# A change to a kernel

A Trainium2 kernel in Tile. Each change is traced through the code before it is run; then its result is given, and at the end why.

## The inputs

From the reference program:

~~~python
D_MODEL = 1024
BATCH = 1
SEQ = 256
DEPTH = 2
HEAD_DIM = 64
D_RNN = D_MODEL // 2
H_RNN = D_RNN // HEAD_DIM
RNN_BLOCK = D_RNN // H_RNN
CONV_W = 4
RG_C = 8.0
H_FOX = (D_MODEL // 2) // HEAD_DIM
FOX_W = H_FOX * HEAD_DIM
H_SB = D_MODEL // HEAD_DIM
SB_W = H_SB * HEAD_DIM
D_FF = 11 * D_MODEL // 4
Q_BLOCK = 128
RMS_EPS = 1e-6
N_EVEN = (DEPTH + 1) // 2
N_ODD = DEPTH // 2
HY_IN = 2 * D_RNN + 3 * FOX_W + H_FOX
HY_MIX = D_RNN + FOX_W
GRID_W = 64
CTX_LEN = 256
A_HEADS = 8
A_KV_HEADS = 2
A_WINDOW = 128
A_BLOCK = 128
B_HEADS = 8
NA_ROWS = 8
NA_COLS = 16
QA_W = A_HEADS * HEAD_DIM
KVA_W = A_KV_HEADS * HEAD_DIM
QKVB_W = B_HEADS * HEAD_DIM
EVEN_SPLITS = (QA_W, QA_W + KVA_W, QA_W + 2 * KVA_W, QA_W + 2 * KVA_W + QKVB_W, QA_W + 2 * KVA_W + 2 * QKVB_W)
EVEN_IN = QA_W + 2 * KVA_W + 3 * QKVB_W
EVEN_OUT = (A_HEADS + B_HEADS) * HEAD_DIM
C_HEADS = 16
C_Q_RANK = 384
C_KV_RANK = 256
C_NOPE = 64
C_ROPE = 32
C_V = 64
C_IN = C_Q_RANK + C_KV_RANK + C_ROPE
def setup_inputs(seed=0):
    out = dict(first_inputs(seed))
    for name, value in second_inputs(seed + 1).items():
        if name != "x":
            out[name + "_2"] = value
    return out
def setup_inputs(seed=0):
    import zlib
    import numpy as np
    out = dict(_drawn_inputs(seed))
    spreads = {}
    factors = {'rg_conv_b': 2.921,
     'rg_gate_b': 8.0,
     'fox_qk_norm': 4.707,
     'norm_mix_2': 8.0,
     'a_q_norm_2': 8.0,
     'a_k_norm_2': 8.0,
     'a_sink_2': 8.0,
     'b_q_norm_2': 8.0,
     'b_k_norm_2': 8.0,
     'b_rpb_2': 8.0,
     'o_qa_norm_2': 8.0,
     'o_kva_norm_2': 7.807,
     'o_qn_nope_2': 8.0,
     'o_qn_rope_2': 8.0,
     'o_kn_nope_2': 8.0,
     'o_kn_rope_2': 8.0}
    for name, (base, spread) in spreads.items():
        noise = np.random.default_rng([zlib.crc32(name.encode()), seed]).standard_normal(out[name].shape)
        drawn = base * np.exp(spread * noise) if base else spread * noise
        out[name] = jnp.asarray(drawn.astype(out[name].dtype))
    for name, factor in factors.items():
        out[name] = (out[name] * factor).astype(out[name].dtype)
    return out
~~~

## The kernel

This version passes the check below. Parts that the changes do not touch are left out, as marked.

~~~python
from contextlib import ExitStack, nullcontext
import numpy as np
import concourse.bass as bass
import concourse.tile as tile
from concourse import mybir
F32 = mybir.dt.float32
F32R = mybir.dt.float32r
I32 = mybir.dt.int32
AF = mybir.ActivationFunctionType
ALU = mybir.AluOpType
AX = mybir.AxisListType
PSUM = bass.MemoryType.PSUM
P = 128
D = 1024
T = 256
FF = 2816
UNIT = 1024
# ... lines 18 to 22 left out
def _pack_a(w, blocks, groups):
    v = w.reshape(-1, P, w.shape[1])
    parts = []
    for n0, nw in blocks:
        k0 = 0
# ... lines 28 to 37 left out
    for _, nw in blocks:
# ... lines 39 to 83 left out
def _const_table():
    cols, at = [], {}
    def put(name, a):
        at[name] = sum(x.shape[1] for x in cols), a.shape[1]
# ... lines 88 to 99 left out
    for t in range(2):
        pos = t * P + p
        row, col = pos // 64, pos % 64
        for nm, hd in (("a", 32), ("m", 16)):
# ... lines 104 to 112 left out
def _small_tables(i):
# ... lines 114 to 122 left out
    def row(name, a):
        a = np.asarray(a, np.float32).reshape(1, -1)
        _ROWS[name] = sum(x.shape[1] for x in rows), a.shape[1]
        rows.append(a)
# ... lines 127 to 152 left out
    c0 = np.clip(c - 8, 0, 48)
# ... lines 154 to 208 left out
class _Kernel:
    def __init__(self, ctx, tc, aps, stages=None, dump=None):
        self.ctx, self.tc, self.nc, self.aps = ctx, tc, tc.nc, aps
# ... lines 212 to 218 left out
    def pool(self, stack, name, bufs=1, **kw):
        return stack.enter_context(self.tc.tile_pool(name=name, bufs=bufs, reuse_waits="tile", **kw))
# ... lines 221 to 226 left out
    def row(self, name):
        o, n = _ROWS[name]
        return self.rows[:, o : o + n]
    def bank(self, tag="mm"):
        return self.ps.tile([P, 512], F32, tag=tag, name=f"{self.phase}_{tag}", bufs=2 if tag == "tr" else 6)
    def evac(self, dst, src):
        self.flip ^= 1
        if self.flip:
            self.nc.scalar.copy(dst, src)
        else:
            self.nc.vector.tensor_copy(dst, src)
    def split(self, hi, lo, src):
        self.last_hi = self.nc.scalar.copy(hi, src)
        self.last_lo = self.nc.vector.tensor_tensor(lo, src, hi.bitcast(F32), ALU.subtract)
    def rsqrt(self, ss, n, scale, eps):
        v = self.sm.tile([P, 16], F32, tag="rs_v", name="rs_v")[:, :n]
        self.nc.vector.tensor_scalar(v, ss, scale, eps, ALU.mult, ALU.add)
        return self.rsqrt_of(v, n)
    def rsqrt_of(self, v, n):
# ... lines 246 to 255 left out
        for _ in range(1 if self.logs else 3):
# ... lines 257 to 260 left out
    def use_logs(self):
        self.logs = True
        with self.tc.issue_after(self.silu.ins) if self.silu is not None else nullcontext():
            self.nc.scalar.preload_act_table_set("natural_log_exp_and_others")
    def bcast_row(self, src, tag="bc", pool=None, bufs=1):
        t = (pool or self.bc).tile([P, D], F32, tag=tag, name=tag, bufs=bufs)
        self.nc.gpsimd.dma_start(t[:], src.broadcast_to([P, D]))
        return t
    def weights(self, stack, name, raws, slots, ahead, stages):
        self.raws, self.slots, self.ahead = raws, slots, ahead
# ... lines 271 to 277 stand in the diff
            name, off, kc, n = self.plan[k]
            raw = self.wp.tile([P, UNIT], F32, tag=f"raw{k % self.raws}", name="raw")
            self.nc.sync.dma_start(raw[:, : kc * n], self.aps[name][:, off : off + kc * n])
            self.raw.append(raw)
    def splits(self, upto):
        while len(self.units) < min(len(self.plan), self.freed + self.slots, upto):
            self.loads()
            k = len(self.units)
            _, _, kc, n = self.plan[k]
# ... lines 287 to 293 stand in the diff
        assert self.plan[self.taken] == (name, off, kc, n), (self.plan[self.taken], (name, off, kc, n))
        self.taken += 1
        self.splits(self.taken + self.ahead)
        return tuple(x.rearrange("p (k n) -> p k n", k=kc) for x in self.units[self.taken - 1])
    def free(self, units):
        self.freed += units
    def mm3(self, out, s, m, first, last):
# ... lines 301 to 303 left out
        self.last_mm = nc.tensor.matmul(out, s[0], m[1], start=False, stop=last)
    def mms(self, out, x, t, k0, w, first, last):
# ... lines 306 to 308 left out
        for kc in range(n):
            s = [h[:, k0 + kc, t * P : (t + 1) * P] for h in x]
            self.mm3(out, s, [h[:, kc, :] for h in w], first and kc == 0, last and kc == n - 1)
    def lin_a(self, name, off, blocks, groups, x, toks, consume, head=0, tail=0, each=None):
        for bi, (_, nw) in enumerate(blocks):
            tt = list(toks(bi) if callable(toks) else toks)
            ps = {t: self.bank() for t in tt}
            units, k0 = [], 0
            for g in groups:
                units.append((off, k0, g))
                off += g * nw
                k0 += g
            nu = len(units)
            lead = head if bi == 0 else 0
            cut = nu - tail if bi == len(blocks) - 1 else nu
            runs = [units[:lead]] if lead else []
            runs += [[u] for u in units[lead:cut]]
            if cut < nu:
                runs.append(units[max(cut, lead) :])
            for run in runs:
                w = [self.wload(name, o, g, nw) for o, _, g in run]
                if each:
                    each(bi, self.last_lo)
                with ExitStack() as order:
                    for t in tt:
                        for (_, k, g), ww in zip(run, w):
                            self.mms(ps[t][:, :nw], x, t, k, ww, k == 0, k + g == k0)
                        if t == tt[-1]:
                            self.free(len(run))
                        if run[-1] is units[-1]:
                            consume(bi, t, ps[t])
                        if len(run) > 1:
                            order.enter_context(self.tc.issue_after(self.last_mm.ins))
        return off
    def lin_k(self, name, x, consume):
        ps = [[self.bank() for _ in range(2)] for _ in range(2)]
# ... lines 345 to 353 left out
    def unit_b(self, name, u, x, nt):
        w = [self.wload(name, (2 * u + i) * UNIT, 4, 256) for i in range(2)]
        if nt == 256:
            b = self.bank()
            outs = [b[:, :256], b[:, 256:]]
        else:
            outs = [self.bank()[:, :], self.bank()[:, :]]
        for c in range(2):
            for kc in range(8):
                s = [h[:, kc % 4, c * P : (c + 1) * P] for h in w[kc // 4]]
                self.mm3(outs[c], s, [h[:, kc, :nt] for h in x], kc == 0, kc == 7)
                if c and kc % 4 == 3:
                    self.free(1)
        return b if nt == 256 else outs
    def head_b(self, name, pairs, x, tiles=2):
        ws = [[self.wload(name, (4 * u + k) * UNIT, 4, 256) for k in range(4)] for u in range(pairs)]
        for t in range(tiles):
            for u in range(pairs):
                b = self.bank()
# ... lines 373 to 376 left out
                    self.free(4)
                yield t, u, b
    def norms(self, xs, mods, dst):
        with ExitStack() as st:
            pool = self.nrm or self.pool(st, "nrm")
# ... lines 382 to 395 stand in the diff
            c = slice(512 * i, 512 * i + 512)
            ins = nc.vector.scalar_tensor_tensor(y[:, c], xt[:, c], r, gain[:, c], ALU.mult, ALU.mult)
# ... lines 398 to 403 stand in the diff
            b = self.bank("tr")
            for j in range(n):
                self.nc.tensor.transpose(b[:, j * P : (j + 1) * P], y[:, (h + j) * P : (h + j + 1) * P], self.cst("ident"))
            src = b[:, : n * P].rearrange("p (k n) -> p k n", k=n)
            self.split(dst[0][:, h : h + n, c0 : c0 + P], dst[1][:, h : h + n, c0 : c0 + P], src)
    def act_pair(self, pool, chunks, nt, tag):
        return [pool.tile([P, chunks, nt], F32R, tag=f"{tag}{s}", name=f"{tag}{s}") for s in "hl"]
    def head_rstd(self, src, nh, hd, mult=1.0):
        sq = self.wk.tile([P, 512], F32, tag="sq", name="sq")
        self.nc.scalar.activation(sq[:, : nh * hd], src, AF.Square)
        ss = self.sm.tile([P, 16], F32, tag="hss", name="hss")
        self.nc.vector.tensor_reduce(
            ss[:, :nh], sq[:, : nh * hd].rearrange("p (h d) -> p h d", h=nh), AX.X, ALU.add
        )
        f = 1.0 / (mult * mult)
        return self.rsqrt(ss[:, :nh], nh, f / hd, EPS * f)
    def scale_heads(self, dst, src, r, nh, hd):
        self.nc.vector.tensor_tensor(
            dst, src.rearrange("p (h d) -> p h d", h=nh), r.unsqueeze(2).to_broadcast([P, nh, hd]), ALU.mult
        )
    def softmax(self, srcs, n, masks=None, scale=1.0, sink=None):
        nc, g = self.nc, len(srcs)
        m = self.sm.tile([P, 4], F32, tag="sm_m", name="sm_m")[:, :g]
        z = self.sm.tile([P, 4], F32, tag="sm_z", name="sm_z")[:, :g]
        p = self.at.tile([P, 2, self.pn], F32, tag="p", name="p", bufs=self.pbufs)
        if masks is not None:
            s = p
            for i in range(g):
                nc.vector.tensor_tensor_reduce(
                    s[:, i, :n], srcs[i], masks[i], 1.0, -3e38, ALU.add, ALU.max, accum_out=m[:, i : i + 1]
                )
            srcs = [s[:, i, :n] for i in range(g)]
        else:
            for i in range(g):
                nc.vector.tensor_reduce(m[:, i : i + 1], srcs[i], AX.X, ALU.max)
        if sink is not None:
            nc.vector.tensor_tensor(m, m, sink.to_broadcast([P, g]), ALU.max)
        nm = self.sm.tile([P, 4], F32, tag="sm_n", name="sm_n")[:, :g]
        nc.vector.tensor_scalar(nm, m, -scale, None, ALU.mult)
        for i in range(g):
            nc.scalar.activation(
                p[:, i, :n], srcs[i], AF.Exp, bias=nm[:, i : i + 1], scale=scale, accum_out=z[:, i : i + 1]
            )
        if sink is not None:
            e = self.sm.tile([P, 4], F32, tag="sm_e", name="sm_e")[:, :g]
            nc.vector.tensor_tensor(e, nm, sink.to_broadcast([P, g]), ALU.add)
            nc.scalar.activation(e, e, AF.Exp)
            nc.vector.tensor_tensor(z, z, e, ALU.add)
        r = self.sm.tile([P, 4], F32, tag="sm_r", name="sm_r")[:, :g]
        nc.vector.reciprocal(r, z)
        for i in range(g):
            nc.vector.tensor_scalar(p[:, i, :n], p[:, i, :n], r[:, i : i + 1], None, ALU.mult)
        return p
    def p_t(self, dst, src, nk, qt, act=False):
        b = self.bank("tr")
        for j in range(nk):
            self.nc.tensor.transpose(b[:, j * P : (j + 1) * P], src[:, j * P : (j + 1) * P], self.cst("ident"))
        evac = self.nc.scalar.copy if act else self.evac
        evac(dst[:, :nk, qt * P : (qt + 1) * P], b[:, : nk * P].rearrange("p (k n) -> p k n", k=nk))
    def pv(self, dst, chunk, c0, v, pts, causal=False):
        nk = pts[0].shape[1]
        b = self.bank()
        for kt in range(nk):
            q0 = P * kt if causal else 0
            for h in range(2):
                self.nc.tensor.matmul(
                    b[64 * h : 64 * h + 64, q0:256], v(h, kt), pts[h][:, kt, q0:], start=kt == 0, stop=kt == nk - 1
                )
        self.split(dst[0][:, chunk, c0 : c0 + 256], dst[1][:, chunk, c0 : c0 + 256], b[:, :256])
    def filler(self, ins=None, n=1):
        if ins is None:
            for _ in self.fill:
                pass
        else:
            with self.tc.issue_after(ins.ins):
                for _ in range(n):
                    next(self.fill, None)
    def ffn(self, l, j, part=None, after=None):
        nc = self.nc
        with ExitStack() as st:
            gain = self.bcast_row(self.aps["rows1"][2 * l + j : 2 * l + j + 1, :])
            h = self.act_pair(self.hp, 8, T, "h")
            self.norms(self.x, [(gain, None)], h)
            big = self.pool(st, f"ffn{l}{j}")
            fw = self.pool(st, f"ffw{l}{j}", 2)
            if self.modc is not None and part is not None:
                self.fill = self.adaln(self.pool(st, f"ad{l}{j}"), part)
            g = self.act_pair(big, 22, T, "g")
            head = 2
            for t, u, ps in self.head_b(f"fin{l}{j}", head, h):
                s = fw.tile([P, 512], F32, tag="s", name="s")
                nc.scalar.activation(s[:, :256], ps[:, :256], AF.Silu)
                nc.vector.tensor_tensor(s[:, 256:], ps[:, 256:], s[:, :256], ALU.mult)
                b = self.bank("tr")
                for k in range(2):
                    nc.tensor.transpose(b[:, k * P : (k + 1) * P], s[:, 256 + k * P : 256 + (k + 1) * P], self.cst("ident"))
                d = [x[:, 2 * u : 2 * u + 2, t * P : (t + 1) * P] for x in g]
                self.split(d[0], d[1], b[:, :256].rearrange("p (k n) -> p k n", k=2))
            for u in range(head, 11):
                a = self.unit_b(f"fin{l}{j}", 2 * u, h, T)
                b = self.unit_b(f"fin{l}{j}", 2 * u + 1, h, T)
                s = fw.tile([P, 512], F32, tag="s", name="s")
                self.silu = nc.scalar.activation(s[:], a[:], AF.Silu)
                ins = nc.vector.tensor_tensor(s[:], b[:], s[:], ALU.mult)
                d = [x[:, 2 * u : 2 * u + 2, :] for x in g]
                self.split(d[0], d[1], s[:].rearrange("p (k n) -> p k n", k=2))
                self.filler(ins, 2)
            if after:
                after()
            def consume(bi, t, ps):
                xs = self.x[t][:, 512 * bi : 512 * bi + 512]
                nc.vector.scalar_tensor_tensor(xs, ps[:], 0.5, xs, ALU.mult, ALU.add)
            self.lin_a(f"fout{l}{j}", 0, _halves(D), G22, g, range(2), consume, tail=4, each=lambda bi, ins: bi or self.filler(ins))
            self.filler()
    def add_x(self, xs):
        def consume(bi, t, ps):
            v = xs[t][:, 512 * bi : 512 * bi + 512]
            self.nc.vector.tensor_tensor(v, ps[:], v, ALU.add)
        return consume
    def add_gated(self, xs, gates):
        def consume(bi, t, ps):
            c = slice(512 * bi, 512 * bi + 512)
            v = self.wk.tile([P, 512], F32, tag="sq", name="sq")
            self.nc.vector.tensor_tensor(v[:], ps[:], gates[t // 2][:, c], ALU.mult)
            self.nc.vector.tensor_tensor(xs[t][:, c], xs[t][:, c], v[:], ALU.add)
        return consume
    def hybrid(self):
        nc = self.nc
        with ExitStack() as st:
            big = self.pool(st, "hy")
            st2 = st.enter_context(ExitStack())
            rg = self.pool(st2, "hyrg")
            self.pn, self.pbufs = T, 2
            gain = self.bcast_row(self.aps["rows1"][4:5, :])
# ... lines 538 to 540 left out
            nc.gpsimd.dma_start(gw[:], self.aps["gatew"].rearrange("p (a b c) -> p a b c", a=2, b=4))
# ... lines 542 to 544 left out
            at = self.at = self.pool(st, "hyat", 2)
            gq = rg.tile([P, 1], F32, name="gq")
            nc.vector.tensor_tensor(gq[:], self.col("foxq"), self.cst("eighth")[:, :1], ALU.mult)
            def heads(g, t, ps):
                rs = self.head_rstd(ps[:], 8, 64)
                tok = at.tile([P, 8, 66], F32, tag="tok", name="tok")
                self.scale_heads(tok[:, :, :64], ps[:], rs, 8, 64)
                c = ct[:, t, 4 * g : 4 * g + 4].unsqueeze(2)
                nc.vector.tensor_copy(tok[:, :4, 64:65], c)
                nc.vector.tensor_scalar(tok[:, 4:, 65:66], c, -1.0, None, ALU.mult)
                nc.gpsimd.memset(tok[:, :4, 65:66], 1.0)
                nc.gpsimd.memset(tok[:, 4:, 64:65], 1.0)
                for k in range(2):
                    b = self.bank("tr")
                    for j in range(4):
                        nc.tensor.transpose(b[:66, j * P : (j + 1) * P], tok[:, 4 * k + j, :], self.cst("ident"))
                    dst = tt[k][:, 4 * g : 4 * g + 4, t * P : (t + 1) * P]
                    src = b[:66, :].rearrange("p (k n) -> p k n", k=4)
                    if k:
                        nc.scalar.activation(dst, src, AF.Copy, scale=self.col("foxk")[:66])
                    else:
                        nc.vector.tensor_scalar(dst, src, gq[:66], None, ALU.mult)
# ... lines 567 to 681 left out
    def stick(self):
        nc = self.nc
        with ExitStack() as st:
# ... lines 685 to 701 left out
            def weights(b, nh, n):
# ... lines 703 to 705 left out
                be = self.at.tile([P, 516], F32, tag="be", name="be")
                al = self.at.tile([P, 512], F32, tag="al", name="al")
                pr = self.at.tile([P, 512], F32, tag="pr", name="pr")
# ... lines 709 to 712 left out
                pv = pr[:].rearrange("p (k n) -> p k n", k=nh)
# ... lines 714 to 719 left out
            for g in range(2):
                self.lin_a(
# ... lines 722 to 728 left out
                    head=0 if g else 4,
# ... lines 730 to 744 left out
                for kk in range(0, 4, 2):
# ... lines 746 to 754 left out
                    for k in range(kk, kk + 2):
                        hd = 8 * g + 2 * k
# ... lines 757 to 765 left out
    def adaln(self, ad, part):
        nc, l = self.nc, part // 2
        js = range(24 * (part % 2), 24 * (part % 2) + 24)
        nconds = 2 if js[0] < 16 or l == 0 else 1
        s = ad.tile([P, nconds, D], F32, name="ad_s")
        nc.gpsimd.dma_start(s[:], self.aps["cond"][:nconds].unsqueeze(0).broadcast_to([P, nconds, D]))
        step = 2 if nconds == 2 else 1
        raws = []
        def load():
            k = len(raws)
            if step * k < len(js):
                raws.append(ad.tile([P, step, D], F32, tag="raw", name="ad_raw", bufs=2))
                off = (js[0] + step * k) * D
                src = self.aps[f"ada{l}"][:, off : off + step * D]
# ... lines 780 to 785 left out
        for i, j in enumerate(js):
            nc_j = 2 if l == 0 or j < 16 else 1
            for c in range(nc_j):
                raw = raws[i // step][:, i % step, :]
                junk = raw if c == nc_j - 1 else ad.tile([P, D], F32, tag="junk", name="ad_junk")[:]
                nc.vector.tensor_tensor_reduce(
                    junk,
                    raw,
# ... lines 794 to 798 left out
                    accum_out=self.modc[l][c][:, j : j + 1],
# ... lines 800 to 803 left out
        if part % 2:
            for c in range(2):
                n = 48 if l == 0 or c == 0 else 16
                b = self.bank("tr")
                nc.tensor.transpose(b[:n, :P], self.modc[l][c][:, :n], self.cst("ident"))
                rows = ad.tile([48, P], F32, tag="adb", name="adb")
                nc.gpsimd.dma_start(rows[:n], self.aps[f"adab{l}"].rearrange("o (a b) -> (o a) b", b=P)[:n])
                nc.vector.tensor_tensor(rows[:n], b[:n, :P], rows[:n], ALU.add)
                nc.gpsimd.dma_start(self.mod[l][c : c + 1, : n * P].rearrange("o (a b) -> (o a) b", b=P), rows[:n])
            yield
    def mod_rows(self, pool, l, c, which, nrm, tag=None):
# ... lines 815 to 821 stand in the diff
        return g, sh
    def gate_row(self, l, c, which, pool=None, tag=None):
        return self.bcast_row(self.mod[l][c : c + 1, D * which : D * which + D], tag or f"g{c}", pool)
    def context(self, part):
        if part == 0:
            self.c = [self.br.tile([P, D], F32, tag=f"c{t}", name=f"c{t}") for t in range(2)]
            for t in range(2):
                self.nc.gpsimd.dma_start(self.c[t][:], self.aps["ctx"][t * P : (t + 1) * P, :])
            self.rows_c = self.mod_rows(self.br, 0, 1, 0, 0, "")
        else:
            self.hc = self.act_pair(self.hp, 8, T, "h")
            for t in range(2):
                self.norm(self.nrm, self.c[t], self.rows_c[0], self.hc, t * P, self.rows_c[1])
            self.rows_x = self.mod_rows(self.br, 0, 0, 0, 0, "")
    def rope_tab(self, nm, row, hd):
        nc = self.nc
        out = []
        g = self.row(row)
        q = hd // 4
        gs = g.rearrange("p (a b c) -> p a b c", a=2, b=2)
        for t in range(2):
            c = self.xp.tile([P, hd], F32, name=f"rc{row}{t}")
            s = self.xp.tile([P, 2, 2, q], F32, name=f"rs{row}{t}")
# ... lines 845 to 848 left out
            out.append((c, s))
        return out
    def rope(self, dst, y, tab, nh, hd):
        nc = self.nc
        c, s = tab
        q = hd // 4
        tmp = self.w2.tile([P, 512], F32, tag="rtmp", name="rtmp")[:, : nh * hd]
# ... lines 856 to 864 left out
        nc.vector.tensor_tensor(dst, y, c[:].unsqueeze(1).to_broadcast([P, nh, hd]), ALU.mult)
        nc.vector.tensor_tensor(dst, dst, tmp.rearrange("p (h d) -> p h d", h=nh), ALU.add)
    def tables(self, pool):
        self.xp = pool
        n = self.aps["srow"].shape[1]
        self.rows = pool.tile([P, n], F32, name="rows")
        self.nc.gpsimd.dma_start(self.rows[:], self.aps["srow"].broadcast_to([P, n]))
        n = _CONST.shape[1] - _NC1
        self.const2 = pool.tile([P, n], F32, name="const2")
        self.nc.gpsimd.dma_start(self.const2[:], self.aps["const"][:, _NC1:])
    def even(self):
        nc = self.nc
        xs = self.x + self.c
        with ExitStack() as st:
# ... lines 879 to 883 left out
            qa = big.tile([P, 4, 2 * T], F32, name="qa")
            qb = big.tile([P, 4, 2 * T], F32, name="qb")
            kb = big.tile([P, 4, 2 * T], F32, name="kb")
            ka = big.tile([P, 2, 2 * T], F32, name="ka")
            va = big.tile([P, 4, P], F32, name="va")
            vb = big.tile([P, 4, 512], F32, name="vb")
            rq = self.rope_tab("a", "aq", 64)
            rk = self.rope_tab("a", "ak", 64)
            s2 = st.enter_context(ExitStack())
            self.w2 = self.pool(s2, "evw", 2)
            def spread(dst, y, n, t, g):
                b = self.bank("tr")
                for k in range(n):
                    nc.tensor.transpose(b[:, k * P : (k + 1) * P], y[:, k * P : (k + 1) * P], self.cst("ident"))
                d = dst[:, :n, t * P : (t + 1) * P]
# ... lines 899 to 903 left out
            def consume(bi, t, ps):
                if bi == 4:
                    self.evac(vb[:, t, :], ps[:])
                    return
                if bi == 1:
                    self.evac(va[:, t, :], ps[:, P : 2 * P])
# ... lines 910 to 917 left out
                    spread(ka, y[:].rearrange("p a b c -> p (a b c)"), 2, t, None if t < 2 else "ak")
# ... lines 919 to 923 left out
                if bi == 0 and t < 2:
                    z = self.w2.tile([P, 8, 64], F32, tag="tz", name="tz")
                    self.rope(z[:], y[:], rq[t], 8, 64)
                    y, g = z, None
                spread({0: qa, 2: qb, 3: kb}[bi], y[:].rearrange("p h d -> p (h d)"), 4, t, g)
# ... lines 929 to 935 stand in the diff
            bias = [self.br.tile([P, 2, 512], F32, tag=f"c{k}", name="bias") for k in range(2)]
# ... lines 937 to 990 stand in the diff
        xs = self.x + (self.c if l == 0 else [])
        nt, per = P * len(xs), 8 if l == 0 else 16
        with ExitStack() as st:
            def rest():
                return self.pool(st, f"ml{l}", 2), self.pool(st, f"mw{l}", 2), self.pool(st, f"mg{l}")
            if l == 0:
                big, fw, self.bc = rest()
            h = self.act_pair(self.pool(st, f"mh{l}"), 8, nt, "h")
            self.norms(xs, lambda p, c: self.mod_rows(p, l, c, 3, 2 + l), h)
            if l:
                big, fw, self.bc = rest()
            gates = [self.gate_row(l, c, 5) for c in range(len(xs) // 2)]
            if l == 0 and self.modc is not None:
                self.fill = self.adaln(self.pool(st, "ad3"), 3)
            for q in range(32 // per):
                g = self.act_pair(big, per, nt, "g")
                head = 0
                if q == 0:
                    head = 1
                    for t, u, ps in self.head_b(f"w1{l}", head, h, len(xs)):
# ... lines 1011 to 1013 left out
                        b = self.bank("tr")
# ... lines 1015 to 1017 left out
                        self.split(d[0], d[1], b[:].rearrange("p (k n) -> p k n", k=4))
                for u in range(2 * head, per // 2):
                    b = self.unit_b(f"w1{l}", q * per // 2 + u, h, nt)
                    self.filler(self.last_lo, 3)
                    for k, src in enumerate([b[:]] if nt == 256 else b):
# ... lines 1023 to 1026 left out
                        if nt == 256:
                            d = [x[:, 2 * u : 2 * u + 2, :] for x in g]
                            self.split(d[0], d[1], s[:].rearrange("p (k n) -> p k n", k=2))
                        else:
                            self.split(g[0][:, 2 * u + k, :], g[1][:, 2 * u + k, :], s[:])
                for e in range(per // 8):
                    gg = [x[:, 8 * e : 8 * e + 8, :] for x in g]
                    self.lin_a(
# ... lines 1035 to 1040 left out
                        self.add_gated(xs, gates),
# ... lines 1042 to 1044 left out
    def odd(self):
        nc = self.nc
        xs = self.x + self.c
        with ExitStack() as st:
# ... lines 1049 to 1052 left out
            self.bc = self.pool(st, "odg")
# ... lines 1054 to 1059 left out
            def latent(ps, n, row, dst, t):
                y = pw.tile([P, 384], F32, tag="ly", name="ly")
                ss = self.sm.tile([P, 1], F32, tag="ss", name="ss")
                nc.scalar.activation(y[:, :n], ps, AF.Square, accum_out=ss[:])
                r = self.rsqrt(ss[:], 1, 1.0 / n, EPS)
                nc.vector.scalar_tensor_tensor(y[:, :n], ps, r, self.row(row), ALU.mult, ALU.mult)
                self.to_t(y, n // P, dst, t * P)
            def c_in(bi, t, ps):
                if bi == 0:
                    latent(ps[:, :384], 384, "qa", cq, t)
# ... lines 1070 to 1075 left out
                    self.rope(kr[:, t : t + 1, :], y[:], rk[t], 1, 32)
                else:
                    nc.vector.tensor_tensor(kr[:, t, :], y[:, 0, :], self.row("kr"), ALU.mult)
            with ExitStack() as s2:
                h = self.act_pair(self.pool(s2, "odh"), 8, 2 * T, "h")
                self.norms(xs, lambda p, c: self.mod_rows(p, 1, c, 0, 1), h)
                self.lin_a("oin", 0, OIN_BLOCKS, G8, h, lambda bi: range(2 if bi == 0 else 4), c_in, head=2)
            at = self.at = self.pool(st, "odat", 2)
            self.pn, self.pbufs = 512, 4
            ot = self.act_pair(self.pool(st, "odo"), 8, T, "o")
            gates = [self.gate_row(1, 0, 2)]
            def heads_t(dst, src, c0, g):
                b = self.bank("tr")
                for k in range(4):
                    nc.tensor.transpose(b[:96, k * P : (k + 1) * P], src[:, k, :], self.cst("ident"))
                nc.scalar.activation(
                    dst[:, :, c0 : c0 + P],
# ... lines 1093 to 1096 left out
            def project(hq):
                qt = pq.tile([96, 4, T], F32, tag="qT", name="qT")
                kt = pq.tile([96, 4, 2 * T], F32, tag="kT", name="kT")
                kv = pq.tile([P, 4, 512], F32, tag="kv", name="kv")
                q = at.tile([P, 2, 384], F32, tag="q", name="q", bufs=1)
                sq = at.tile([P, 4, 256], F32, tag="osq", name="osq", bufs=1)
                self.lin_a(
                    "ukv", hq * 2 * 512, [(0, 512)], (2,), ck, range(4), lambda bi, t, ps: nc.scalar.copy(kv[:, t, :], ps[:])
                )
                kn = kv[:, :, :256]
                nc.scalar.activation(sq[:], kn, AF.Square)
                v = self.sm.tile([P, 16], F32, tag="hss", name="hss")
                nc.vector.tensor_reduce(v[:], sq[:].rearrange("p t (h d) -> p (t h) d", h=4), AX.X, ALU.add)
                r = self.rsqrt(v[:], 16, 1.0 / 64, EPS)
                tk = at.tile([P, 4, 4, 96], F32, tag="tk", name="tk", bufs=1)
# ... lines 1112 to 1119 left out
                self.lin_a(
                    "uq", hq * 3 * 384, [(0, 384)], GUQ, cq, range(2), lambda bi, t, ps: nc.scalar.copy(q[:, t, :], ps[:, :384])
                )
                s = sq[:].rearrange("p a b -> p (a b)")[:, :768].rearrange("p (t n) -> p t n", t=2)
                nc.scalar.activation(s, q[:], AF.Square)
# ... lines 1125 to 1130 left out
                tq = at.tile([P, 2, 4, 96], F32, tag="tq", name="tq", bufs=1)
                y = at.tile([P, 2, 4, 32], F32, tag="yqr", name="yqr", bufs=1)
                for o, n, dst in ((0, 64, tq[:, :, :, :64]), (4, 32, y[:])):
                    src = q[:, :, 64 * o : 64 * o + 4 * n].rearrange("p t (h d) -> p t h d", h=4)
                    nc.vector.tensor_tensor(
                        dst, src, r[:, :, o : o + 4].unsqueeze(3).to_broadcast([P, 2, 4, n]), ALU.mult
# ... lines 1137 to 1140 left out
                for t in range(4):
                    heads_t(kt, tk[:, t], t * P, "mk")
                yield
                for t in range(2):
                    heads_t(qt, tq[:, t], t * P, "mq")
                yield qt, kt, kv
            def probs(qt_, kt_, hd):
                srcs = []
                for qt in range(2):
                    b = self.bank()
                    nc.tensor.matmul(b[:], qt_[:, hd, qt * P : (qt + 1) * P], kt_[:, hd, :], start=True, stop=True)
                    srcs.append(b[:])
                return self.softmax(srcs, 512, None, 96.0**-0.5)
            pts = [None, None]
            def values(p, kv, hd):
                k = hd % 2
                pts[k] = at.tile([P, 4, T], F32, tag=f"pt{k}", name="pt", bufs=1)
                for qt in range(2):
                    self.p_t(pts[k], p[:, qt, :], 4, qt, True)
                if k:
                    o = 256 + 64 * (hd % 4 - 1)
                    self.pv(ot, hd // 2, 0, lambda k, kt: kv[:, kt, o + 64 * k : o + 64 * k + 64], pts)
            new = project(0)
            for _ in range(3):
                next(new)
            cur, last = next(new), None
            for hq in range(4):
                qt_, kt_, kv = cur
                new = project(hq + 1) if hq < 3 else iter(())
                p0 = probs(qt_, kt_, 0)
                if last:
                    values(*last)
                next(new, None)
                p1 = probs(qt_, kt_, 1)
                next(new, None)
                values(p0, kv, 4 * hq)
                p2 = probs(qt_, kt_, 2)
                next(new, None)
                values(p1, kv, 4 * hq + 1)
                p3 = probs(qt_, kt_, 3)
                cur = next(new, None)
                values(p2, kv, 4 * hq + 2)
                last = p3, kv, 4 * hq + 3
            values(*last)
            self.lin_k("oout", ot, self.add_gated(self.x, gates))
    def run(self):
        nc, ctx, a = self.nc, self.ctx, self.aps
        on = lambda s: self.stages is None or s in self.stages
        self.ps = self.pool(ctx, "ps", space=PSUM)
        cp = self.pool(ctx, "cp")
        self.xp = cp
# ... lines 1192 to 1207 left out
        one = [x for x in names if x[:3] in ("ffn", "mix")]
        two = names[len(one) :]
        right = ctx.enter_context(ExitStack())
# ... lines 1211 to 1213 left out
        with ExitStack() as st:
            self.hp = self.pool(st, "hp1")
            self.bc = self.pool(st, "bc1")
            self.nrm = self.pool(st, "nrm1")
            self.weights(right, "wp1", 4, 8, 4, one)
            for self.phase in one:
                l, j = int(self.phase[3]), int(self.phase[-1])
                if self.phase == "mix0":
                    self.hybrid()
                elif self.phase == "mix1":
                    self.stick()
                elif self.phase != "ffn11" or not on("even"):
                    self.ffn(l, j, 2 * l + j)
                else:
                    self.br = self.pool(st, "br")
                    self.context(0)
                    self.ffn(l, j, None, lambda: self.context(1))
            if on("even") and not on("ffn11"):
                self.br = self.pool(st, "br")
                self.context(0)
                self.context(1)
            right.close()
            self.use_logs()
            pool = self.pool(right, "c", side="right")
            self.c = [pool.tile([P, D], F32, name=f"c{t}") for t in range(2)]
# ... lines 1239 to 1244 left out
        self.nrm = None
        for self.phase in two:
            if self.phase == "odd":
                self.odd()
            elif self.phase != "even":
# ... lines 1250 to 1258 left out
def _build(tc, aps, stages=None, dump=None):
    with ExitStack() as ctx:
        _Kernel(ctx, tc, aps, stages, dump).run()
def kernel(**inputs):
# ... lines 1263 to 1266 left out
    aps, arrays = {}, {}
    for name, v in a.items():
        arrays[f"in_{name}_dram"] = v
        aps[name] = nc.dram_tensor(
            f"in_{name}_dram", v.shape, mybir.dt.from_np(v.dtype), kind="ExternalInput"
        ).ap()
    aps["out"] = nc.dram_tensor("out_0_dram", (T, D), F32, kind="ExternalOutput").ap()
    with tile.TileContext(nc, schedule_with_timeline_sim=True) as tc:
        _build(tc, aps)
    r = _run(nc, [arrays], core_ids=[0])
    return np.asarray(r.results[0]["out_0_dram"]).reshape(1, T, D)
~~~

## The check

Each version is built for the chip and then run in the instruction-level simulator with its race detector on. The run must end, and the outputs must be finite and agree with the reference within bounds. A version can fail by a data race, a semaphore race, a deadlock, NaN or inf, wrong values, a read of memory that it has not written, or a refusal by the build. The simulator fills memory that was never written with NaN and refuses most reads of bytes that still belong to an earlier tile. Tile gives a tile its slot at its first write; tiles of one tag take their slots in the order in which the code first writes them, while other ready work may be reordered; a deadlock over slots is found when the kernel is built. The race detector takes semaphore waits and drains, with what follows from them, as order. Queue order serves between TensorE's matmuls and transposes, except in the row-tile case below; on another engine it does not order a compute instruction's write after an earlier compute instruction's read, whatever the distance. It also counts as data races, when nothing orders them, two engines on one PSUM bank and 32-partition quadrant, reads included; two matmuls from different row tiles of one tiling mode into one bank and quadrant; and two Pool instructions in which different Q7 cores both read or both write the same 16 partitions, the cores being counted from each operand's start partition. A wait on an engine's compute instruction covers its earlier compute instructions. Most reads of SBUF or PSUM bytes last written under another tensor's name are refused, padding included.

## Change 1, to the kernel above

~~~diff
--- before.py
+++ after.py
@@ -271,7 +271,7 @@
         self.wp = self.pool(stack, name, side="right")
         self.plan = [u for x in stages for u in _stage_units(x)]
         self.taken = self.freed = 0
-        self.raw, self.units = [], []
+        self.raw, self.units, self.guard = [], [], ()
     def loads(self):
         while len(self.raw) < min(len(self.plan), len(self.units) + self.raws):
             k = len(self.raw)
@@ -287,7 +287,10 @@
             hi, lo = [
                 self.wp.tile([P, UNIT], F32R, tag=f"{x}{k % self.slots}", name=x)[:, : kc * n] for x in ("hi", "lo")
             ]
-            self.split(hi, lo, self.raw[k][:, : kc * n])
+            with ExitStack() as order:
+                for ins in self.guard:
+                    order.enter_context(self.tc.issue_after(ins.ins))
+                self.split(hi, lo, self.raw[k][:, : kc * n])
             self.units.append((hi, lo))
         self.loads()
     def wload(self, name, off, kc, n):
@@ -382,14 +385,15 @@
             if callable(mods):
                 mods = [mods(pool, c) for c in range(len(xs) // 2)]
             for t, xt in enumerate(xs):
-                self.norm(pool, xt, mods[t // 2][0], dst, t * P, mods[t // 2][1])
+                sq, y = self.norm(pool, xt, mods[t // 2][0], dst, t * P, mods[t // 2][1])
+                self.guard = (sq if t < 2 else self.guard[0], y if t == 0 else self.guard[1])
     def norm(self, pool, xt, gain, dst, c0, shift=None):
         nc = self.nc
         y = pool.tile([P, D], F32, tag="y", name="y", bufs=2)
         ss = self.sm.tile([P, 2], F32, tag="ss", name="ss")
         for i in range(2):
             c = slice(512 * i, 512 * i + 512)
-            nc.scalar.activation(y[:, c], xt[:, c], AF.Square, accum_out=ss[:, i : i + 1])
+            sq = nc.scalar.activation(y[:, c], xt[:, c], AF.Square, accum_out=ss[:, i : i + 1])
         nc.vector.tensor_tensor(ss[:, :1], ss[:, :1], ss[:, 1:], ALU.add)
         r = self.rsqrt(ss[:, :1], 1, 1.0 / D, EPS)
         for i in range(2):
@@ -398,6 +402,7 @@
             if shift is not None:
                 ins = nc.vector.tensor_tensor(y[:, c], y[:, c], shift[:, c], ALU.add)
         self.to_t(y, 8, dst, c0)
+        return sq, ins
     def to_t(self, y, chunks, dst, c0):
         for h in range(0, chunks, 4):
             n = min(4, chunks - h)
@@ -815,7 +820,7 @@
         nc = self.nc
         m = self.mod[l][c : c + 1]
         tag = c if tag is None else tag
-        g = self.bcast_row(self.aps["rows2"][nrm : nrm + 1, :], f"g{tag}", pool)
+        g = self.bcast_row(self.aps["rows2"][nrm : nrm + 1, :], "bc" if tag == "" else f"g{tag}", self.bc if tag == "" else pool)
         sh = self.bcast_row(m[:, D * which : D * which + D], f"sh{tag}", pool)
         sc = self.bcast_row(m[:, D * (which + 1) : D * (which + 2)], "y", self.nrm or pool, 2)
         nc.vector.scalar_tensor_tensor(g[:], sc[:], 1.0, g[:], ALU.add, ALU.mult)
@@ -929,7 +934,7 @@
             self.lin_a("ein", 0, EVEN_BLOCKS, G8, h, (2, 3, 0, 1), consume, head=2)
             s2.close()
             self.at = self.pool(st, "evat", 2)
-            self.pn, self.pbufs = 512, 2
+            self.pn, self.pbufs = 512, 4
             oc = self.act_pair(self.hp, 8, T, "h")
             ox = self.act_pair(big, 8, T, "h")
             win = [self.cst(f"win{t}") for t in range(2)]
@@ -937,54 +942,53 @@
             bias = [bias[k // 2][:, k % 2, :] for k in range(4)]
             for k in range(4):
                 nc.vector.memset(bias[k][:, T:], 0.0)
-            def head(q, kk, hd, base, masks, sink, qs, keys):
-                r = slice(base, base + 64)
-                n = keys.stop - keys.start
-                pt = self.at.tile([P, 4, T], F32, tag=f"pt{hd % 2}", name="pt")
+            def probs(lat, glob, hd):
+                pr, r = hd // 2, slice(64 * (hd % 2), 64 * (hd % 2) + 64)
+                q, kk = (qa[:, pr], ka[:, pr // 2]) if glob else (qb[:, pr], kb[:, pr])
+                qs, keys, n = (0, slice(0, 2 * T), 2 * T) if lat else (T, slice(T, 2 * T), T)
+                masks = sink = None
+                if glob:
+                    sink = self.row("sink")[:, hd : hd + 1]
+                    masks = win if lat else None
+                elif lat:
+                    masks = [bias[2 * (hd % 2) + qt] for qt in range(2)]
+                    for qt in range(2):
+                        nc.gpsimd.dma_start(
+                            masks[qt][:, :T], self.aps["bias"][hd * T + qt * P : hd * T + (qt + 1) * P, :]
+                        )
                 srcs = []
-                b = self.bank() if n == 256 else None
+                b = None if lat else self.bank()
                 for qt in range(2):
-                    if n == 512:
-                        b = self.bank()
-                    o = b[:, :512] if n == 512 else b[:, 256 * qt : 256 * qt + 256]
+                    b = self.bank() if lat else b
+                    o = b[:, :n] if lat else b[:, n * qt : n * qt + n]
                     nc.tensor.matmul(o, q[r, qs + qt * P : qs + (qt + 1) * P], kk[r, keys], start=True, stop=True)
                     srcs.append(o)
-                p = self.softmax(srcs, n, masks, 1.0, sink)
+                return self.softmax(srcs, n, masks, 1.0, sink), n // P
+            pts = [None, None]
+            def values(lat, glob, hd, p, nk):
+                k, pr, k0 = hd % 2, hd // 2, 0 if lat else 2
+                pts[k] = self.at.tile([P, 4, T], F32, tag=f"pt{k}", name="pt", bufs=1)[:, :nk]
                 for qt in range(2):
-                    self.p_t(pt[:, : n // P], p[:, qt, :], n // P, qt)
-                return pt[:, : n // P]
+                    self.p_t(pts[k], p[:, qt, :], nk, qt, qt == 0)
+                if k:
+                    v, o = (va, [64 * (pr // 2)] * 2) if glob else (vb, [128 * pr, 128 * pr + 64])
+                    self.pv(
+                        ox if lat else oc,
+                        pr if glob else 4 + pr,
+                        0,
+                        lambda k, kt: v[:, k0 + kt, o[k] : o[k] + 64],
+                        pts,
+                    )
+            queue = []
             for lat in (True, False):
-                qs = 0 if lat else T
-                ot = ox if lat else oc
-                keys = slice(0 if lat else T, 2 * T)
-                k0 = 0 if lat else 2
-                for pr in range(4):
-                    pts = []
-                    for k in range(2):
-                        hd = 2 * pr + k
-                        sink = self.row("sink")[:, hd : hd + 1]
-                        pts.append(
-                            head(qa[:, pr], ka[:, pr // 2], hd, 64 * k, win if lat else None, sink, qs, keys)
-                        )
-                    g = pr // 2
-                    self.pv(ot, pr, 0, lambda k, kt: va[:, k0 + kt, 64 * g : 64 * g + 64], pts)
-                for pr in range(4):
-                    pts = []
-                    for k in range(2):
-                        hd = 2 * pr + k
-                        masks = None
-                        if lat:
-                            masks = [bias[2 * k + qt] for qt in range(2)]
-                            for qt in range(2):
-                                nc.gpsimd.dma_start(
-                                    bias[2 * k + qt][:, :T],
-                                    self.aps["bias"][hd * T + qt * P : hd * T + (qt + 1) * P, :],
-                                )
-                        pts.append(head(qb[:, pr], kb[:, pr], hd, 64 * k, masks, None, qs, keys))
-                    self.pv(
-                        ot, 4 + pr, 0, lambda k, kt: vb[:, k0 + kt, 64 * (2 * pr + k) : 64 * (2 * pr + k) + 64], pts
-                    )
-            gates = [self.gate_row(0, c, 2, self.br, ("g", "sh")[c]) for c in range(2)]
+                for glob in (True, False):
+                    for hd in range(8):
+                        queue.append((lat, glob, hd) + probs(lat, glob, hd))
+                        if len(queue) > 2:
+                            values(*queue.pop(0))
+            for x in queue:
+                values(*x)
+            gates = [self.gate_row(0, 0, 2, self.bc, "bc"), self.gate_row(0, 1, 2, self.br, "sh")]
             self.lin_a("eout", 0, _halves(D), G8, [ox, oc], range(4), self.add_gated(xs, gates), tail=2)
     def mlp(self, l):
         nc = self.nc
~~~

### Trace

1. The diff, hunk by hunk.
 - `weights`: adds `self.guard = ()`.
 - `splits`: the split of each unit is traced inside `issue_after` for every guard instruction; tags `hi*`, `lo*`.
 - `norms`/`norm`: `norm` returns its last Square and its last Vector instruction on `y`; `norms` keeps them in `self.guard`.
 - `mod_rows`: when `tag == ""`, the gain row `g` moves from tag `g` of `pool` to tag `bc` of `self.bc`.
 - `even`, `pbufs`: tag `p` goes from 2 to 4 slots.
 - `even`, heads: `head` becomes `probs` and `values` with a queue; tags `p`, `pt0`, `pt1` (bufs 1), PSUM tags `mm` and `tr`, the four `bias` halves.
 - `even`, gates: condition 0's gate goes to `self.bc` tag `bc`, condition 1's to `br` tag `sh`.

2. Guard values. For t=0, `self.guard = (sq if t < 2 else self.guard[0], y if t == 0 else self.guard[1])` gives (sq0, y0). For t=1 it gives (sq1, y0), and for t=2 and later both stay. With `guard = ()` the conditional never evaluates `self.guard[0]`, because t=0 takes the first arms. `ins` in `norm` is bound in the second loop in both trips. `context(1)` ignores the returned tuple. The names are sound.

3. Can the guard edge close a cycle? `self.split(hi, lo, ...)` traces one ScalarE copy and one VectorE subtract. The first is put behind a Square, the second behind a VectorE stt or add, since an edge applies to the guard's own engine. Guards are earlier in code than any split traced under them. Does a guard wait on a later split? The norm reads `xt`, a gain, a shift where one is given, and `y`; its residual depends only on units taken earlier in code. The edge points backwards, so on its own it closes no cycle. It carries no wait of its own, and the data dependencies of the split remain tracked.

4. `mod_rows` with tag `""`. The new line is `g = self.bcast_row(..., "bc" if tag == "" else f"g{tag}", self.bc if tag == "" else pool)`. `bcast_row` has `bufs=1` and tiles with `tag=tag, bufs=bufs`. So `g` shares a single slot with every default `bcast_row` call on the same `self.bc`. Who else uses that slot while `g` lives?
 - `context(0)`: `self.rows_c = self.mod_rows(self.br, 0, 1, 0, 0, "")`.
 - `context(1)`: `self.norm(self.nrm, self.c[t], self.rows_c[0], self.hc, t * P, self.rows_c[1])`, then `self.rows_x = self.mod_rows(...)`.
 - `ffn`: `gain = self.bcast_row(self.aps["rows1"][2 * l + j : 2 * l + j + 1, :])`, default tag `bc`, default pool `self.bc`.

5. Order for phase `ffn11` with `stages` None, so that `on` is true everywhere. The branch `elif self.phase != "ffn11" or not on("even")` is false, and the else runs `self.br = self.pool(st, "br")`, `self.context(0)`, `self.ffn(l, j, None, lambda: self.context(1))`. `self.bc` is `bc1` throughout, set once before the loop; the printed `ffn` does not reassign it. The `bc` tiles are thus, in code order:
 - G1 = `rows_c[0]`, written in `context(0)`;
 - G2 = `gain`, written at the top of `ffn`;
 - G3 = `rows_x[0]`, written in `context(1)`.

 G1's last readers are the stt instructions of the two context norms, and `context(1)` runs as `after()`, behind all of the units of the first FFN product. G2 cannot be written until G1 is released, that is, until both those norms have read it.

6. Question: can the context norms read G1 without G2 first? The scheduler may take ready work out of code order, so code position alone does not settle it. `self.c[t]` is loaded by DMA in `context(0)` and needs nothing from the FFN. `self.norm` takes `y = pool.tile([P, D], F32, tag="y", name="y", bufs=2)` in `self.nrm`, and `norms` uses `pool = self.nrm or ...`, the same pool `nrm1`. The `y` tiles in code order from `context(0)`:
 - `sc` of `rows_c` (also tag `y`, `self.nrm or pool`, bufs 2), released after G1 is formed;
 - Y0, Y1 for the FFN's `self.x[0]` and `self.x[1]`;
 - Y2, Y3 for `self.c[0]` and `self.c[1]`;
 - `sc` of `rows_x`.

 First writes within a tag keep that order. Y0 and Y1 may be written by their Squares, which need only `x`. Then both slots are held.

7. Following it on. Y2's first write, the Square on `self.c[0]`, needs Y0 or Y1 released. Y0's release needs its transposes, which need `nc.vector.scalar_tensor_tensor(y[:, c], xt[:, c], r, gain[:, c], ...)`, which reads G2. G2's DMA needs the slot of G1. G1's release needs the stt on Y2 and on Y3. Y2 needs the release of Y0. The ring is G2 → G1's release → Y2's stt → Y2's slot → Y0's release → Y0's stt → G2. No reordering breaks it: Y2 cannot overtake Y0 and Y1 in the tag, and G2 cannot overtake G1.

8. A check of the former code against this: G1 was then tag `g` of `br`, apart from `bc`, so G2 had the slot as soon as the previous phase's gain was done. The context norms then waited for Y0 and Y1 only, and the ring was open. The changed line is what closes it. A second reason to doubt any way out: `self.hc` takes the `hh`/`hl` slots of `hp`, still held by the FFN's `h`, though the ring exists already without that.

9. The remaining places. `pbufs` 4: a `p` tile is 2·512·4 = 4096 bytes, so +8192; `pt0`, `pt1` fall from two slots to one at 4·256·4 = 4096 each, so −8192. The sum in `evat` is unchanged.

10. The queue: trip 1 and 2 only append; trip 3 (hd 2) appends and runs `values` on hd 0; trip 4 runs hd 1 and, with k=1, `pv`. Three `p` tiles are live at most when the pop starts, against four slots. The last trip leaves two for `for x in queue`. Pairs (even, odd) stay consecutive across the glob/lat changes, since each group has eight heads. `v` and `o` are bound in the same call that uses them. At hd 3, glob: chunk 1, `o = [0, 0]`, the same as the removed `64 * g` with g=0. For hd 5, not glob: pr 2, `o = [256, 320]`, as before.

11. The bias halves: head hd+2 reloads `masks[qt]` after the softmax of hd has read it; Tile tracks that write after read on the same tile, and the columns from T on keep their memset zeros. The latent mask of `win` is a constant. `p_t(..., qt == 0)` puts one evacuation on ScalarE, legal for a PSUM read. `gates` taking tag `bc` follows the use of `rows_x[0]`; how `even` uses that row stands in lines left out.

12. Weighing. The attention rewrite and the guards show no fault. The ring over tags `bc` and `y` in `ffn11` is independent of schedule and is met while slots are allotted, before any simulation. Forecast: the build reports a deadlock over slots, with the `gain` DMA of `ffn11` waiting on the release of `rows_c[0]`.

Verdict before the run: it deadlocks (chance of passing: 4 in 100).

### Result

The version deadlocked.

~~~text
DeadlockException: Deadlock detected!
Tile bc_8596 (needed by I-8597, InstDMACopy from kernel.py::267) is waiting for a slot of tag 'bc' (without tag= or offset=, a tile's tag is its name) of pool 'bc1' (bufs=1); all of that tag's slots are held by bc_8589.
Tile raw_8684 (needed by I-8685, InstDMACopy from kernel.py::280) is waiting for a slot of tag 'raw3' of pool 'wp1' (bufs=1); all of that tag's slots are held by raw_8508.
Tile raw_8690 (needed by I-8691, InstDMACopy from kernel.py::280) is waiting for a slot of tag 'raw0' of pool 'wp1' (bufs=1); all of that tag's slots are held by raw_8514.
Tile raw_8696 (needed by I-8697, InstDMACopy from kernel.py::280) is waiting for a slot of tag 'raw1' of pool 'wp1' (bufs=1); all of that tag's slots are held by raw_8520.
Tile raw_8702 (needed by I-8703, InstDMACopy from kernel.py::280) is waiting for a slot of tag 'raw2' of pool 'wp1' (bufs=1); all of that tag's slots are held by raw_8526.
Tile bias_11684 (needed by I-11686, InstMemset from kernel.py::944) is waiting for a slot of tag 'c0' of pool 'br' (bufs=1); all of that tag's slots are held by c0_8585.
Tile bias_11685 (needed by I-11688, InstMemset from kernel.py::944) is waiting for a slot of tag 'c1' of pool 'br' (bufs=1); all of that tag's slots are held by c1_8586.
Tile sh_10179 (needed by I-10180, InstDMACopy from kernel.py::267) is waiting for a slot of tag 'sh' (without tag= or offset=, a tile's tag is its name) of pool 'br' (bufs=1); all of that tag's slots are held by sh_8591.
Tile y_10101 (needed by I-10103, InstActivation from kernel.py::396) is waiting for a slot of tag 'y' (without tag= or offset=, a tile's tag is its name) of pool 'nrm1' (bufs=2); all of that tag's slots are held by y_8600, y_8636.
If the tiles on a line above must be live at the same time, raise bufs= for their tag or give some of them another tag.
  line 1278, in kernel: with tile.TileContext(nc, schedule_with_timeline_sim=True) as tc:
~~~

## Trying a fix

Step 7 names the ring. `bc_8596` is `gain`, kept out by `bc_8589`, the gain row of `rows_c`; `y_8600` and `y_8636` hold both `nrm1` slots. The repair must form `rows_c[0]` after `gain` in code order; moving it into `context(1)` keeps the shared slot.

~~~diff
--- before.py
+++ after.py
@@ -833,6 +833,6 @@
             for t in range(2):
                 self.nc.gpsimd.dma_start(self.c[t][:], self.aps["ctx"][t * P : (t + 1) * P, :])
+        else:
             self.rows_c = self.mod_rows(self.br, 0, 1, 0, 0, "")
-        else:
             self.hc = self.act_pair(self.hp, 8, T, "h")
             for t in range(2):
~~~

Tag `bc` now runs `gain`, `rows_c[0]`, `rows_x[0]`, each released by norms that precede the next row in code. Tag `y` runs Y0, Y1, the context scale row, Y2, Y3, the latent scale row, and no reader waits for a later tile. No tile is added. The remaining risk is another `bc` tile, or another fault that the deadlock hid, in the left-out lines of `even`; a pass is likely. Chance of passing: 84 in 100.

The patched version passed the check.

The pass confirms that forming `rows_c` in `context(1)` opens the ring; the patched version was not run on a chip. The patch cures the fault and keeps the shared slot. It gives up tracing `rows_c` ahead of the FFN. "must form `rows_c[0]` after `gain`" is too strong: returning that row to tag `g` of `br`, where it stood before change 1, would open the ring too, though that was not run. The guards and the attention rewrite passed with the rest, not alone.

## Why change 1 failed

The rule that decides is Tile's slot order: first writes of one tag keep code order, and with `bufs=1` the next tile waits until the last reader of the one before is done. The one-slot default of `bcast_row` and the two slots of `y` also stand in the kernel before change 1; there tag `g` of `br` kept `rows_c[0]` apart from `gain`.

On a chip. The build stops while the instructions are being ordered, so no program exists and nothing reaches a chip.

The trace in hindsight. The cause was reached. Step 7 decided it, resting on the code order in steps 5 and 6; the message shows the same holders.

Step 8 is false in "The context norms then waited for Y0 and Y1 only": their splits into `self.hc` also wait for the `hh`/`hl` slots that the FFN's `h` holds, as that step's own last sentence says. That wait is also no "second reason to doubt any way out": in each context norm the reads of `rows_c[0]` come before the splits into `self.hc`, so the `hh`/`hl` slots do not hold up the release of that row. The recounts in steps 9 and 10 hold: 4096 bytes per `p` and per `pt` tile, +8192 against −8192, and `[256, 320]` for head 5.

The patched version leaves the guards and the attention queue as change 1 wrote them, so what steps 2, 3, 10 and 11 say of them is borne out as far as the check goes. Step 11 left the use of `rows_x[0]` to unprinted lines; step 5's claim that `self.bc` stays `bc1` in `ffn11` is confirmed by the message.

To carry over. When a change moves a tile onto a shared tag, list that tag's tiles in order of first write and check that, wherever a tile must wait for a slot, the last reader of some tile holding one can run without anything that needs the waiting tile, following the slots of other tags such as `y` as well.
